# A change to a kernel

A Trainium2 kernel in raw Bass. Each change is traced through the code before it is run; then its result is given, and at the end why.

## The inputs

From the reference program:

~~~python
D_MODEL = 1024
BATCH = 1
SEQ = 256
DEPTH = 1
CHUNK = 64
PLE_DIM = 256
HEAD_DIM = 64
SWA_HEADS = 8
SWA_KV_HEADS = 2
SWA_GROUP = SWA_HEADS // SWA_KV_HEADS
WINDOW = 128
SWA_BLOCK = WINDOW
FOX_HEADS = 8
FOX_BLOCK = 128
D_FF = 4 * D_MODEL
N_BRANCH = 2
RMS_EPS = 1e-6
SWA_Q = SWA_HEADS * HEAD_DIM
SWA_KV = SWA_KV_HEADS * HEAD_DIM
FOX_W = FOX_HEADS * HEAD_DIM
GATE_W = N_BRANCH * D_MODEL
SPLIT_POINTS = tuple(np.cumsum([SWA_Q, SWA_KV, SWA_KV, FOX_W, FOX_W, FOX_W, FOX_HEADS]).tolist())
D_IN = SPLIT_POINTS[-1] + GATE_W
N_HEADS_A = 8
HEAD_DIM_A = 64
ROT_DIM = HEAD_DIM_A // 4
ROPE_THETA = 500000.0
N_HEADS_IDX = 8
HEAD_DIM_IDX = 64
TOPK_MAX = 256
Q_BLOCK = 128
N_HEADS_R = 4
HEAD_DIM_RK = 128
HEAD_DIM_RV = 256
RET_CHUNK = 128
RET_THETA = 10000.0
D_FF_2 = 2816
NORM_EPS = 1e-6
NEG = -1e30
D_IN_2 = sum(SPLIT_SIZES)
_drawn_inputs = setup_inputs
def setup_inputs(seed=0):
    out = dict(first_inputs(seed))
    for name, value in second_inputs(seed + 1).items():
        if name != "x":
            out[name + "_2"] = value
    return out
def setup_inputs(seed=0):
    import zlib
    import numpy as np
    out = dict(_drawn_inputs(seed))
    spreads = {}
    factors = {'g_mix': 6.805,
     'swa_sinks': 8.0,
     'g_mlp': 3.138,
     'g_ple': 132.809,
     'g_final': 2.716,
     'b_ada_2': 4.975,
     'norm1_w_2': 8.0,
     'gn_w_2': 8.0,
     'norm2_w_2': 8.0,
     'final_norm_w_2': 24.104}
    for name, (base, spread) in spreads.items():
        noise = np.random.default_rng([zlib.crc32(name.encode()), seed]).standard_normal(out[name].shape)
        drawn = base * np.exp(spread * noise) if base else spread * noise
        out[name] = __import__('jax').numpy.asarray(drawn.astype(out[name].dtype))
    for name, factor in factors.items():
        out[name] = (out[name] * factor).astype(out[name].dtype)
    return out
~~~

## The kernel

This version passes the check below. Parts that the changes do not touch are left out, as marked.

~~~python
from contextlib import ExitStack
import numpy as np
import concourse.bass as bass
from concourse import mybir
P = 128
F32 = mybir.dt.float32
F32R = mybir.dt.float32r
BF16 = mybir.dt.bfloat16
ALU = mybir.AluOpType
ACT = mybir.ActivationFunctionType
AX = mybir.AxisListType
SEQ = 256
TILES = SEQ // P
D = 1024
KT = D // P
HD = 64
HEADS = 8
# ... lines 18 to 27 left out
KEYS = P + SEQ
TILE_KEYS = [(0, P), (P, KEYS)]
# ... lines 30 to 39 left out
C_CAUSAL = C_SWA + KEYS
C_UPPER = C_CAUSAL + KEYS
# ... lines 42 to 46 left out
C_COLS = C_SLOPE + HEADS // 2
def constants():
# ... lines 49 to 57 left out
    c[:, C_SLOPE:C_COLS] = 2.0 ** (2 * np.arange(HEADS // 2)[None, :] + 1 + q // HD)
# ... lines 59 to 66 left out
    decay = np.zeros((P, R_HEADS, KEYS), np.float64)
# ... lines 68 to 73 left out
    decay = (decay * R_DK ** -0.5).astype(np.float32).reshape(P, R_HEADS * KEYS)
    return c, decay
SIGNALS = {
# ... lines 77 to 98 left out
    "pt_done": "PE: probabilities transposed", "pt_copied": "ACT: their copy", "pv_done": "PE: heads' outputs",
    "aT_hi": "ACT: pairs of heads, upper halves", "aT_lo": "DVE: pairs of heads, lower halves",
# ... lines 101 to 112 left out
    "ffn_minor": "ACT: copies of the minor products of a chunk's gate and up part", "ffn_sums": "DVE: a chunk's gate (odd counts) and up part (even) out of their banks", "ffn_tanh": "ACT: tanh(gate / 2)", "ffn_silu": "DVE: twice silu", "ffn_hid": "DVE: twice the hidden units",     "ffn_hi": "ACT: upper halves", "ffn_lo": "DVE: lower halves", "ffn_out": "PE: the output's banks", "out_gated": "DVE: units of w_out times the gate's columns", "down_gated": "DVE: units of w_ffn_down times the gate's columns", "y_scaled": "ACT: parts of the output scaled",
# ... lines 114 to 132 left out
def build(nc, x, p, g_mix, w_in, b_forget, swa_sinks, w_br_swa, w_br_fox, w_mix_out, g_mlp, w_ff1, w_ff2,
# ... lines 134 to 138 left out
    def wide(w, kt):
        return w.rearrange("(k p) (h n) -> p k h n", p=P, n=512)[:, kt, :, :]
# ... lines 141 to 211 left out
    with ExitStack() as ctx:
# ... lines 213 to 215 left out
        def sem(name):
            return sems[name]
# ... lines 218 to 223 left out
        sT_hi, sT_lo = sT[:, :, 0, :], sT[:, :, 1, :]
        h = sb("h", [P, TILES, D])
        nat = sb("nat", [P, 2, TILES, 512])
# ... lines 227 to 229 left out
        selected = sb("selected", [P, KEYS])
        one_row = sb("one_row", [P, 64])
        halves = sb("halves", [P, 32])
        cum = sb("cum", [HEADS, KEYS])
        root_row = sb("root_row", [P, 2, SEQ])
        cum_dram = nc.dram_tensor("forget_sums", (HEADS, KEYS), F32, kind="Internal").ap()
# ... lines 236 to 243 left out
        causal = cst[:, C_CAUSAL:C_CAUSAL + KEYS]
        distance = cst[:, C_SWA:C_SWA + KEYS]
# ... lines 246 to 268 left out
        lf = sm(2 * HEADS).rearrange("p (t n) -> p t n", t=2)
# ... lines 270 to 280 left out
        grstd = sm(8).rearrange("p (r t) -> p r t", r=4)
        gshift = sm(8).rearrange("p (r t) -> p r t", r=4)
        def z(c0, *dims):
            n = int(np.prod(dims))
            assert c0 + n <= Z.shape[1]
            v = Z[:, c0:c0 + n]
            if len(dims) == 2:
                v = v.rearrange("p (a b) -> p a b", a=dims[0])
            if len(dims) == 3:
                v = v.rearrange("p (a b c) -> p a b c", a=dims[0], b=dims[1])
            assert len(dims) <= 3
# ... lines 292 to 297 stand in the diff
        qbT = z(4224, 4, SEQ)
        kb_pad = z(5248, 4, 2, SEQ)
        vb_pad = z(7296, TILES, 17 * HD)
        gates = z(9472, TILES, 2, D)
        forget = z(13568, HEADS, KEYS)
        ada_acc = z(0, 6 * D)
        ada_raw = z(6 * D, 4, 1536)
        p_sb = z(6 * D + 6144, TILES, SEQ)
        pg = z(8 * D, TILES, D)
        g_row = z(12800, D)
        pp0 = z(6 * D, 512)
# ... lines 309 to 312 left out
        score = z(3072, KEYS)
        work = z(3456, KEYS)
        decay = z(1536, R_HEADS, KEYS)
        qsT = z(3840, 4, SEQ)
        ks_pad = z(4864, 4, 2, SEQ)
        vs_pad = z(6912, TILES, 17 * HD)
# ... lines 319 to 331 left out
        B = ctx.enter_context(nc.psum_tensor("B", [P, 8, 512], F32))
# ... lines 333 to 396 left out
        def _(pool):
# ... lines 398 to 407 left out
            zero(va_pad[:, :, :])
            zero(kb_pad[:, :, :, :])
            zero(vb_pad[:, :, :])
# ... lines 411 to 427 left out
            with pool.Fori(1, KT) as kt:
                for q in range(4):
                    pool.wait_ge(sem("ada_used"), kt * 4 + (q - 3))
                    pool.dma_start(ada_raw[:, q, :], wa[:, bass.ds(kt, 1), 1536 * q:1536 * (q + 1)].rearrange("p k n -> p (k n)")).then_inc(sem(f"ada_in{q}"), 16)
# ... lines 432 to 455 left out
            zero(vs_pad[:, :, :])
# ... lines 457 to 467 left out
        def _(act):
            done = [0]
            def split_hi(u, n, landed_at, used_at):
# ... lines 471 to 476 left out
                nc.scalar.activation(w_hi[:, u % SPLIT, :, 0:n], raw[:, st.slot[u], :, 0:n], ACT.Copy).then_inc(hi_done, 1)
# ... lines 478 to 482 left out
            def wide_hi(banks, dst, kt0, scale=None, bias=None):
                for i, b in enumerate(banks):
                    act.wait_ge(sem("wt_done"), wt[0] + 1)
                    for kk in range(2):
                        kt = kt0 + 2 * i + kk
                        src = B[:, b, kk * SEQ:(kk + 1) * SEQ]
                        if scale is None:
                            if kk == 0:
                                last = nc.scalar.activation(dst[:, kt:kt + 2, :], B[:, b, :].rearrange("p (k n) -> p k n", k=2), ACT.Copy)
                        elif bias is None:
                            last = nc.scalar.activation(dst[:, kt, :], src, ACT.Copy, scale=vec[:, scale + kt:scale + kt + 1])
                        else:
                            last = nc.scalar.activation(dst[:, kt, :], src, ACT.Identity, scale=scale[:, kt:kt + 1], bias=bias[:, kt:kt + 1])
# ... lines 496 to 503 left out
                    if squared_so_far[0]:
                        act.wait_ge(sem("squares"), squared_so_far[0])
                    nc.scalar.activation(junk[:, :], src[:, t, 512 * half:512 * half + 512], ACT.Square, scale=D ** -0.5,
                                         accum_out=sq[:, k, half, t:t + 1]).then_inc(sem("squares"), 1)
                    squared_so_far[0] += 1
            def head_exp(n, swa):
                act.wait_ge(sem("rmin_done"), n + 1)
                for t, (k0, k1) in enumerate(TILE_KEYS):
                    last = nc.scalar.activation(prob[:, n % 2, k0:k1], prob[:, n % 2, k0:k1], ACT.Exp, scale=-1.0,
                                                bias=rmin[:, n, t:t + 1], accum_out=psum_e[:, n, t:t + 1])
                if swa:
                    last = nc.scalar.activation(esink[:, n, :], rmin[:, n, :], ACT.Exp, bias=sink[:, n:n + 1])
# ... lines 516 to 524 stand in the diff
            def to_nat(k, t, src, scale, dst=None):
                return nc.scalar.activation(nat[:, k % 2, t, 0:512] if dst is None else dst, src, ACT.Copy, scale=scale)
            act.dma_start(cst[:, C_IDENT:C_IDENT + P], consts[:, C_IDENT:C_IDENT + P]).then_inc(sem("ident_in"), 16)
            act.dma_start(vrows[0:8, :], g_mix[0].rearrange("(k p) -> k p", p=P)).then_inc(sem("g_mix_in"), 16)
            act.wait_ge(sem("vec_T"), 1)
            nc.scalar.activation(vec[:, 0:8], B[:, 7, 0:8], ACT.Copy).then_inc(sem("vec_done"), 1)
            act.wait_ge(sem("vec_done"), 1)
            for kk, (bank, x_half) in enumerate(((2, sem("x_hi")), (6, sem("wt_hi")))):
                act.wait_ge((sem("x_T"), sem("wt_done"))[kk], 1)
                nc.scalar.activation(xT_hi[:, kk, :], B[:, bank, 0:SEQ], ACT.Copy,
                                     scale=vec[:, V_GMIX + kk:V_GMIX + kk + 1]).then_inc(x_half, 1)
                if kk == 0:
                    act.wait_ge(sem("first_in"), 16)
                    nc.scalar.activation(w_hi[:, 0, 0, :], raw[:, 0, 0, :], ACT.Copy).then_inc(sem("first_hi"), 1)
            wt[0] = 1
            act.wait_ge(landed[0], 16)
            nc.scalar.activation(w_hi[:, 0, 1, :], raw[:, 0, 1, :], ACT.Copy).then_inc(hi_done, 1)
# ... lines 542 to 544 left out
            for kk, upper_half in enumerate((sem("second_hi"), hi_done)):
                nc.scalar.activation(w_hi[:, 1, kk, :], raw[:, st.slot[1], kk, :], ACT.Copy).then_inc(upper_half, 1)
# ... lines 547 to 556 left out
            for c in range(5):
                split_to(4 * c + 3 + AHEAD)
                if c == 1:
                    act.wait_ge(sem("roots_out"), 1)
                    for i, factor in enumerate((1.0, -HD ** -0.5)):
                        last = nc.scalar.activation(root_row[:, i, :], B[:, 6, 0:SEQ], ACT.Copy, scale=factor)
                    last.then_inc(sem("root_rows"), 1)
                    act.wait_ge(sem("vec_T"), 2)
                    nc.scalar.activation(vec[:, 8:], B[:, 7, 8:V_ROWS], ACT.Copy).then_inc(sem("vec_done"), 1)
                act.wait_ge(units_used, 4 * c + 4)
                if 2 <= c < 4:
# ... lines 568 to 570 left out
                    for b, bank in enumerate(((0, 6), (2, 4))[c - 2]):
                        nc.scalar.activation(nat[:, 0, b, :].rearrange("p (k n) -> p k n", k=2), B[:, bank:bank + 2, SEQ:2 * SEQ], ACT.Copy)\
# ... lines 573 to 576 left out
                for t in range(TILES):
                    bank = B[:, 2 * (c % 2) + t, :]
                    r = rstd[:, 0, t:t + 1]
                    if c == 1:
                        for dup in range(2):
                            to_nat(1, t, bank[:, 0:P].rearrange("p (g d) -> p g d", g=2), r,
                                   nat[:, 1, t, 0:2 * P].rearrange("p (g u d) -> p g u d", g=2, u=2)[:, :, dup, :])
                        to_nat(1, t, bank[:, P:2 * P].rearrange("p (h d) -> p h d", d=HD), r, values(va_pad)[:, t, :, :])
                        last = to_nat(1, t, bank[:, 2 * P:4 * P].rearrange("p (h d) -> p h d", d=HD), r, values(vb_pad)[:, t, 0:4, :])
                    elif c == 4:
                        to_nat(0, t, bank[:, 2 * P:2 * P + 8], r, fz[:, t, :])
                        last = to_nat(0, t, bank[:, 0:2 * P].rearrange("p (h d) -> p h d", d=HD), r, values(vb_pad)[:, t, 4:8, :])
# ... lines 589 to 591 left out
            for n in range(2 * HEADS + 4):
# ... lines 593 to 602 left out
                if n == 0:
                    act.wait_ge(sem("f_logit"), 1)
                    nc.scalar.activation(fa, fz, ACT.Abs).then_inc(sem("f_act"), 1)
                    act.wait_ge(sem("f_act"), 1)
                    nc.scalar.activation(fa, fa, ACT.Exp, scale=-1.0).then_inc(sem("f_act"), 1)
                    act.wait_ge(sem("f_act"), 2)
                    nc.scalar.activation(fa, fa, ACT.Ln, bias=1.0).then_inc(sem("f_act"), 1)
                if n == 1:
                    act.wait_ge(sem("cum_done"), 1)
                    nc.scalar.activation(cum[:, :], B[0:HEADS, 7, 0:KEYS], ACT.Copy).then_inc(sem("cum_out"), 1)
                if 0 <= n - 2 < 16:
# ... lines 614 to 621 stand in the diff
            wide_hi((0, 1), xT_hi, 4)
            split_to(U_MO + 6 + AHEAD)
            wide_hi((4, 5), sT_hi, 0, V_GMLP)
            split_to(U_MO + 7 + AHEAD)
            nc.scalar.activation(ctmp, vec[:, V_C:V_C + 8], ACT.Tanh, scale=0.5).then_inc(sem("c_tanh"), 1)
            split_to(U_FF + AHEAD)
            wide_hi((6, 7), sT_hi, 4, V_GMLP)
            for half in range(2):
                squares(1, half, sem("h_done"), 2 * half + 1)
            split_to(U_FF + 1 + AHEAD)
            def hidden_minor(j_done, chunks):
                for b in range(2):
# ... lines 634 to 637 left out
                    nc.scalar.activation(nat[:, 0, b, :].rearrange("p (k n) -> p k n", k=2), B[:, 2 * b:2 * b + 2, SEQ:2 * SEQ], ACT.Copy)\
                        .then_inc(sem("hid_minor"), 1)
            def relu2(count):
                for b in range(2):
                    act.wait_ge(sem("hid_sums"), count - 1 + b)
                    nc.scalar.activation(nat[:, 0, b, :], nat[:, 0, b, :], ACT.Relu).then_inc(sem("relu"), 1)
            def square(count):
                for b in range(2):
                    act.wait_ge(sem("relu"), count - 1 + b)
                    nc.scalar.activation(nat[:, 1, b, :], nat[:, 0, b, :], ACT.Square).then_inc(sem("squared"), 1)
            def hidden_hi(b, count):
                act.wait_ge(sem("squared"), count)
                nc.scalar.activation(xT_hi[:, 2 * b:2 * b + 2, :], nat[:, 1, b, :].rearrange("p (k n) -> p k n", k=2),
                                     ACT.Copy).then_inc(sem("hid_hi"), 1)
            split_to(U_FF + 3 + AHEAD)
            for b in range(2):
# ... lines 654 to 657 left out
                nc.scalar.activation(nat[:, 0, b, :], B[:, 2 + b, :], ACT.Relu).then_inc(sem("relu"), 1)
# ... lines 659 to 661 left out
            with act.Fori(1, FF_CHUNKS) as j:
                def loop_split(r):
# ... lines 664 to 666 left out
                    nc.scalar.activation(w_hi[:, u % SPLIT, :, :], raw[:, st.slot[u], :, :], ACT.Copy).then_inc(hi_done, 1)
# ... lines 668 to 682 left out
            nc.scalar.activation(xT_hi[:, 4:6, :], B[:, 0, :].rearrange("p (k n) -> p k n", k=2), ACT.Copy).then_inc(sem("pT_hi"), 1)
            split_to(U_FFE + 3 + AHEAD)
            wide_hi((4, 5), sT_hi, 0, V_GPLE)
            split_to(U_PG + 2)
            wide_hi((6, 7), sT_hi, 4, V_GPLE)
            act.wait_ge(units_used, U_PP + 2)
            nc.scalar.activation(pp0, B[:, 0, :], ACT.Copy).then_inc(sem("pp0_done"), 1)
# ... lines 690 to 702 left out
            nc.scalar.activation(ada_rows, B[:, 0, :], ACT.Copy).then_inc(sem("ada_rows_out"), 1)
# ... lines 704 to 742 left out
            for q in range(60):
# ... lines 744 to 746 left out
                if q == 1:
                    act.wait_ge(sem("gate_sum"), 1)
                    nc.scalar.activation(gate_rows, B[:, 4, :], ACT.Copy).then_inc(sem("gate_rows_out"), 1)
                    act.wait_ge(sem("ada_rows_2"), 1)
                    act.wait_ge(sem("ada_rows_in"), 16)
                    nc.scalar.activation(ada_rows, B[:, 5, :], ACT.Copy).then_inc(sem("ada_rows_out"), 1)
                if q % 4 == 3:
# ... lines 754 to 756 left out
                    for t in range(TILES):
                        bank = B[:, 2 * (c % 2) + t, :]
                        if c == 0:
                            to_nat(0, t, bank[:, 0:SEQ], HD ** -0.5, nat[:, 0, t, SEQ:2 * SEQ])
                            for dup in range(2):
                                to_nat(1, t, bank[:, SEQ:SEQ + HD], 1.0, nat[:, 1, t, dup * HD:(dup + 1) * HD])
                            last = to_nat(1, t, bank[:, SEQ + HD:SEQ + HD + 8], HEADS ** -0.5, iw[:, t, :])
                        elif c == 1:
                            last = to_nat(0, t, bank[:, 0:SEQ], HD ** -0.5, nat[:, 0, t, 0:SEQ])
                        elif c in (2, 3, 5, 6):
                            last = to_nat({2: 0, 3: 1, 5: 0, 6: 1}[c], t, bank, -HD ** -0.5 if c == 2 else 1.0)
                        elif c == 4:
                            act.wait_ge(sem("pads_zero"), 7)
                            last = to_nat(0, t, bank.rearrange("p (h d) -> p h d", d=HD), 1.0, values(vs_pad)[:, t, :, :])
# ... lines 771 to 774 left out
                        else:
                            if c == 11 and t == 0:
                                act.wait_ge(sem("aT_lo"), 12)
                            last = nc.scalar.activation(gates2[(c - 11) // 2, (c - 11) % 2][:, t, :], bank, ACT.Tanh, scale=0.5)
                    last.then_inc(sem("evac"), 1)
                if 13 <= q < 21:
                    i = q - 13
                    act.wait_ge(sem("index_done"), i + 1)
                    if i >= 2:
                        act.wait_ge(sem("index_sum"), i - 1)
                    nc.scalar.activation(prob[:, i % 2, :], B[:, 4 + i % 2, 0:KEYS], ACT.Relu).then_inc(sem("index_relu"), 1)
                if 35 <= q < 43:
# ... lines 787 to 794 stand in the diff
                    if i >= 2:
                        act.wait_ge(sem("y_gated"), 2 * i - 2)
                    for t in range(TILES):
                        last = nc.scalar.activation(nat[:, i % 2, t, 0:R_DV], B[:, 6 + i % 2, t * R_DV:(t + 1) * R_DV], ACT.Identity,
                                                    scale=grstd[:, i, t:t + 1], bias=gshift[:, i, t:t + 1])
                    last.then_inc(sem("og_done"), 1)
            wide_hi((4, 5), xT_hi, 0, V_GN)
            wide_hi((6, 7), xT_hi, 4, V_GN)
            split_to(U_WO)
            wide_hi((2, 3), sT_hi, 0)
            split_to(U_WO + 1 + AHEAD)
            wide_hi((0, 1), sT_hi, 4)
# ... lines 807 to 819 left out
            def ffn_hi(par, count):
                act.wait_ge(sem("ffn_hid"), count)
                nc.scalar.activation(sT_hi[:, 2 * par:2 * par + 2, :], ffn_hid[:, par, :].rearrange("p (k n) -> p k n", k=2),
                                     ACT.Copy).then_inc(sem("ffn_hi"), 1)
            def ffn_minor(par, count, used):
                act.wait_ge(sem("first_bank"), count)
                for i, v in enumerate((ffn_gate, ffn_hid)):
                    if i:
                        act.wait_ge(units_used, used)
                    nc.scalar.activation(v[:, par, :].rearrange("p (k n) -> p k n", k=2), B[:, 2 * i:2 * i + 2, SEQ:2 * SEQ], ACT.Copy)\
# ... lines 830 to 837 left out
            def ffn_two_chunks(i, last):
                def ffn_split(q):
# ... lines 840 to 846 left out
                    nc.scalar.activation(w_hi[:, u % SPLIT, :, :], raw[:, st.slot[u], :, :], ACT.Copy).then_inc(hi_done, 1)
# ... lines 848 to 858 left out
            def scale_out(i, t, c0, n, at):
                nc.scalar.activation(h[:, t, c0:c0 + n], temp[:, i, at:at + n], ACT.Copy, scale=rstd[:, 6, t:t + 1]).then_inc(sem("y_scaled"), 1)
# ... lines 861 to 875 left out
        def _(dve):
# ... lines 877 to 882 left out
            def split_to(u_last):
                for u in range(done[0], u_last + 1):
                    dve.wait_ge(hi_done, u + 1)
                    n = spans(u)
                    nc.vector.tensor_tensor(w_lo[:, u % SPLIT, :, 0:n], raw[:, st.slot[u], :, 0:n],
                                            w_hi[:, u % SPLIT, :, 0:n].bitcast(F32), ALU.subtract).then_inc(lo_done, 1)
                done[0] = max(done[0], u_last + 1)
            wt = [0]
            def wide_lo(banks, hi, lo, kt0, scale=None):
                for i, b in enumerate(banks):
                    dve.wait_ge(sem("wt_hi"), wt[0] + 1)
                    k = kt0 + 2 * i
                    if scale is None:
                        last = nc.vector.tensor_tensor(lo[:, k:k + 2, :], B[:, b, :].rearrange("p (k n) -> p k n", k=2),
                                                       hi[:, k:k + 2, :].bitcast(F32), ALU.subtract)
                    else:
                        for kt in (k, k + 1):
                            last = nc.vector.scalar_tensor_tensor(lo[:, kt, :], B[:, b, (kt - k) * SEQ:(kt - k + 1) * SEQ],
                                                                  vec[:, scale + kt:scale + kt + 1], hi[:, kt, :].bitcast(F32),
                                                                  ALU.mult, ALU.subtract)
# ... lines 903 to 937 left out
                    dve.wait_ge(sem("pt_done"), n - 1)
                for t, (k0, k1) in enumerate(TILE_KEYS):
                    last = nc.vector.tensor_tensor_reduce(prob[:, n % 2, k0:k1], B[:, 4 + n % 2, k0:k1], table[:, k0:k1], slope, floor,
                                                          ALU.add, ALU.min, rmin[:, n, t:t + 1])
                last.then_inc(sem("rmin_done"), 1)
            def head_norm(n, swa):
                dve.wait_ge(sem("exp_done"), n + 1)
                if swa:
                    link(nc.vector.tensor_tensor(psum_e[:, n, :], psum_e[:, n, :], esink[:, n, :], ALU.add))
                link(nc.vector.reciprocal(rden[:, n, :], psum_e[:, n, :]))
                for t, (k0, k1) in enumerate(TILE_KEYS):
                    last = nc.vector.tensor_scalar(prob[:, n % 2, k0:k1], prob[:, n % 2, k0:k1], rden[:, n, t:t + 1], None, ALU.mult)
                last.then_inc(sem("probs_done"), 1)
            def head_out_lo(m, kt):
                dve.wait_ge(sem("aT_hi"), m + 1)
                nc.vector.tensor_tensor(sT_lo[:, kt, :], B[:, 7, (m % 2) * SEQ:(m % 2 + 1) * SEQ],
                                        sT_hi[:, kt, :].bitcast(F32), ALU.subtract).then_inc(sem("aT_lo"), 1)
            def mask_tables(i):
                dve.wait_ge(sem("bias_in"), 16)
                diagonal = forget[:, i:i + 2, :].rearrange("p h (a b) -> p h a b", b=P)[:, :, 0:3:2, :]
                mask = causal[:, None, 0:P].to_broadcast([P, 2, P])
                nc.vector.tensor_tensor(diagonal, diagonal, mask[:, :, None, :].to_broadcast([P, 2, 2, P]), ALU.add).then_inc(sem("bias_table"), 1)
            nc.vector.memset(one_row[:, :], 0.0).then_inc(sem("zeros"), 1)
            dve.wait_ge(sem("zeros"), 1)
            nc.vector.memset(one_row[:, 31:32], 1.0)
            nc.vector.memset(halves[:, :], 0.5)
            nc.vector.memset(ones, 1.0).then_inc(sem("ones"), 1)
            dve.wait_ge(sem("vec_done"), 1)
            for kk, (x_upper, x_lower, upper_half, lower_half) in enumerate(((sem("x_hi"), sem("x_lo"), sem("first_hi"), sem("first_lo")),
                                                                             (sem("wt_hi"), sem("wt_lo"), hi_done, lo_done))):
                dve.wait_ge(x_upper, 1)
                nc.vector.scalar_tensor_tensor(xT_lo[:, kk, :], B[:, (2, 6)[kk], 0:SEQ], vec[:, V_GMIX + kk:V_GMIX + kk + 1],
                                               xT_hi[:, kk, :].bitcast(F32), ALU.mult, ALU.subtract).then_inc(x_lower, 1)
                dve.wait_ge(upper_half, 1)
                nc.vector.tensor_tensor(w_lo[:, 0, kk, :], raw[:, 0, kk, :], w_hi[:, 0, kk, :].bitcast(F32),
                                        ALU.subtract).then_inc(lower_half, 1)
# ... lines 974 to 976 left out
            for kk, (upper_half, lower_half) in enumerate(((sem("second_hi"), sem("second_lo")), (hi_done, lo_done))):
                dve.wait_ge(upper_half, 1 + kk)
                nc.vector.tensor_tensor(w_lo[:, 1, kk, :], raw[:, st.slot[1], kk, :], w_hi[:, 1, kk, :].bitcast(F32),
                                        ALU.subtract).then_inc(lower_half, 1)
# ... lines 981 to 993 left out
            def qk_columns(chunk, banks, dst, root, units=None):
                for b, bank in enumerate(banks):
                    v = nat[:, 0, b, :].rearrange("p (k n) -> p k n", k=2)
# ... lines 997 to 1024 left out
            for t in range(TILES):
                last = nc.vector.tensor_tensor(fz[:, t, :], fz[:, t, :], bf, ALU.add)
            last.then_inc(sem("f_logit"), 1)
            for n in range(2 * HEADS + 4):
                if n == 0:
                    dve.wait_ge(sem("f_act"), 3)
                    nc.vector.scalar_tensor_tensor(lf, fz, 0.0, fa, ALU.min, ALU.subtract).then_inc(sem("log_f"), 1)
                if n < HEADS:
                    head_min(n, distance, 2.0 ** -(n + 1), nsink[:, n:n + 1])
                elif n < 16:
                    dve.wait_ge(sem("bias_table"), (n - HEADS) // 2 + 1)
                    head_min(n, forget[:, n - HEADS, :])
# ... lines 1037 to 1044 stand in the diff
                for t in range(TILES):
                    v = gates[:, t, g, 512 * half:512 * half + 512]
                    nc.vector.scalar_tensor_tensor(v, v, 1.0, B[:, bank + t, :], ALU.add, ALU.mult).then_inc(sem("gated"), 1)
            def merge(half, count):
                for t in range(TILES):
                    dve.wait_ge(sem("gated"), count + t + 1)
                    nc.vector.tensor_tensor(nat[:, half, t, :], gates[:, t, 0, 512 * half:512 * half + 512],
                                            gates[:, t, 1, 512 * half:512 * half + 512], ALU.add).then_inc(sem("mixed_done"), 1)
            def add_h(t, half, bank, factor=1.0):
                v = h[:, t, 512 * half:512 * half + 512]
                nc.vector.scalar_tensor_tensor(v, B[:, bank, :], factor, v, ALU.mult, ALU.add).then_inc(sem("h_done"), 1)
# ... lines 1056 to 1077 left out
            wide_lo((4, 5), sT_hi, sT_lo, 0, V_GMLP)
# ... lines 1079 to 1087 left out
            wide_lo((6, 7), sT_hi, sT_lo, 4, V_GMLP)
# ... lines 1089 to 1099 left out
            def hidden_lo(i, count):
                    dve.wait_ge(sem("hid_hi"), count)
                    nc.vector.tensor_tensor(xT_lo[:, 2 * i:2 * i + 2, :], nat[:, 1, i, :].rearrange("p (k n) -> p k n", k=2),
                                            xT_hi[:, 2 * i:2 * i + 2, :].bitcast(F32), ALU.subtract).then_inc(sem("hid_lo"), 1)
            def hidden_sums(count):
                for b in range(2):
                    v = nat[:, 0, b, :].rearrange("p (k n) -> p k n", k=2)
# ... lines 1107 to 1110 left out
            with dve.Fori(1, FF_CHUNKS) as j:
# ... lines 1112 to 1114 left out
                for r in range(AHEAD, 8 + AHEAD):
                    u = U_FFL + r
                    dve.wait_ge(hi_done, j * 8 + (u - 7))
                    nc.vector.tensor_tensor(w_lo[:, u % SPLIT, :, :], raw[:, st.slot[u], :, :],
                                            w_hi[:, u % SPLIT, :, :].bitcast(F32), ALU.subtract).then_inc(lo_done, 1)
# ... lines 1120 to 1132 left out
            nc.vector.tensor_tensor(xT_lo[:, 4:6, :], B[:, 0, :].rearrange("p (k n) -> p k n", k=2), xT_hi[:, 4:6, :].bitcast(F32),
                                    ALU.subtract).then_inc(sem("pT_lo"), 1)
# ... lines 1135 to 1142 left out
            wide_lo((4, 5), sT_hi, sT_lo, 0, V_GPLE)
            split_to(U_PG + 2)
            wide_lo((6, 7), sT_hi, sT_lo, 4, V_GPLE)
# ... lines 1146 to 1182 left out
            def split_modulated(t, kt0, buf, pairs=(0, 1)):
# ... lines 1184 to 1188 left out
                for pair in pairs:
# ... lines 1190 to 1192 left out
                    nc.vector.tensor_tensor(xT_lo[:, k:k + 2, rows], v[:, 2 * pair:2 * pair + 2, :], xT_hi[:, k:k + 2, rows].bitcast(F32),
                                            ALU.subtract).then_inc(sem("affine_lo"), 1)
# ... lines 1195 to 1222 left out
            def rotate(x1, x2, cos, sin, shape):
# ... lines 1224 to 1229 left out
                nc.vector.tensor_tensor(x1, v[0], v[1], ALU.subtract)
                link(nc.vector.tensor_tensor(x2, x2, cos, ALU.mult))
                nc.vector.tensor_tensor(x2, v[2], x2, ALU.add).then_inc(sem("roped"), 1)
            def rope(k, heads):
                v = nat[:, k % 2, :, 0:heads * HD].rearrange("p t (h d) -> p t h d", d=HD)
                tab = [cst[:, c:c + 16].rearrange("p (t d) -> p t d", t=2)[:, :, None, :].to_broadcast([P, 2, heads, 8]) for c in (C_COS_A, C_SIN_A)]
                rotate(v[:, :, :, 0:8], v[:, :, :, 8:16], *tab, (2, heads, 8))
            def rope_full(k):
                v = nat[:, k % 2, :, :].rearrange("p t (h d) -> p t h d", d=R_DK)
# ... lines 1239 to 1241 left out
            ROPE = {8: ((4, HEADS), (5, 2)), 12: ((6, HEADS),), 16: ((7, HEADS),)}
            COPY = {11: (4, iqT, (6, 7), 2), 16: (6, qsT, (6, 7), 2), 28: (8, qrT, (6, 7), 2), 32: (9, krT, (6, 7), 2)}
            COPY_HALVES = {12: (5, ik_pad, (4,), 1, 5), 20: (7, ks_pad, (6, 7), 2, 6)}
            for q in range(60):
# ... lines 1246 to 1280 left out
                if q in TOP_ROUNDS:
                    i = TOP_ROUNDS.index(q)
                    if i == 0:
                        dve.wait_ge(sem("index_sum"), HEADS)
                    src = work if i else score
                    for t, (k0, k1) in enumerate(TILE_KEYS):
                        last = nc.vector.max(top8[:, t, :], src[:, k0:k1])
                    link(last)
                    for t, (k0, k1) in enumerate(TILE_KEYS):
                        last = nc.vector.match_replace(work[:, k0:k1], top8[:, t, :], src[:, k0:k1], TAKEN)
                    link(last)
# ... lines 1292 to 1299 stand in the diff
                        v = gr[:, t, 512 * (c - 10):512 * (c - 9)]
                        nc.vector.scalar_tensor_tensor(v, v, 1.0, B[:, 2 * ((c - 1) % 2) + t, :], ALU.add, ALU.mult).then_inc(sem("gr_done"), 1)
                if q >= 44 and (q - 44) % 3 == 0 and (q - 44) // 3 < R_HEADS:
                    i = (q - 44) // 3
                    dve.wait_ge(sem("decay_in"), 16)
                    dve.wait_ge(sem("kq_done"), i + 1)
                    if i >= 2:
                        dve.wait_ge(sem("av_done"), i - 1)
                    nc.vector.tensor_tensor(prob[:, i % 2, :], B[:, 4 + i % 2, 0:KEYS], decay[:, i, :], ALU.mult).then_inc(sem("decayed"), 1)
                if q >= 46 and (q - 46) % 3 == 0 and (q - 46) // 3 < R_HEADS:
                    i = (q - 46) // 3
# ... lines 1311 to 1323 left out
                if q >= 48 and (q - 48) % 3 == 0 and (q - 48) // 3 < R_HEADS:
                    i = (q - 48) // 3
                    dve.wait_ge(sem("og_done"), i + 1)
                    for t in range(TILES):
                        v = gr[:, t, i * R_DV:(i + 1) * R_DV]
                        nc.vector.tensor_tensor(v, nat[:, i % 2, t, 0:R_DV], v, ALU.mult).then_inc(sem("y_gated"), 1)
# ... lines 1330 to 1335 left out
            def merge2(half, count):
                for t in range(TILES):
                    dve.wait_ge(sem("gated"), count + t + 1)
                    nc.vector.tensor_tensor(nat[:, half, t, :], gates2[0, half][:, t, :], gates2[1, half][:, t, :], ALU.add)\
# ... lines 1340 to 1364 left out
            wide_lo((2, 3), sT_hi, sT_lo, 0)
# ... lines 1366 to 1372 left out
            wide_lo((0, 1), sT_hi, sT_lo, 4)
# ... lines 1374 to 1398 left out
            def ffn_lo(par, count):
                dve.wait_ge(sem("ffn_hi"), count)
                nc.vector.tensor_tensor(sT_lo[:, 2 * par:2 * par + 2, :], ffn_hid[:, par, :].rearrange("p (k n) -> p k n", k=2),
                                        sT_hi[:, 2 * par:2 * par + 2, :].bitcast(F32), ALU.subtract).then_inc(sem("ffn_lo"), 1)
# ... lines 1403 to 1415 left out
            def ffn_two_chunks(i, last):
                def ffn_split(q):
                    u = U_FNL + q
                    dve.wait_ge(hi_done, i * 12 + (u + 1))
                    nc.vector.tensor_tensor(w_lo[:, u % SPLIT, :, :], raw[:, st.slot[u], :, :],
                                            w_hi[:, u % SPLIT, :, :].bitcast(F32), ALU.subtract).then_inc(lo_done, 1)
# ... lines 1422 to 1467 left out
            link(nc.vector.tensor_tensor_reduce(nat[:, 0, 0, 0:SEQ], last_piece, last_piece, 1.0 / D, EPS, ALU.mult, ALU.add, sq_end))
# ... lines 1469 to 1476 left out
        def _(pe):
# ... lines 1478 to 1585 left out
            def unit_wide(u, xh, xl, kt, banks, first, last, closed=None):
                s = u % SPLIT
                for t in range(TILES):
                    rows = slice(t * P, (t + 1) * P)
                    for half in range(2):
                        m = mm3(B[:, banks[t][half], :], xh[:, kt, rows], xl[:, kt, rows], w_hi[:, s, half, :], w_lo[:, s, half, :],
# ... lines 1592 to 1595 left out
                    for kk in range(nk):
                        for t in range(TILES):
                            m = nc.tensor.transpose(B[:, b, kk * SEQ + t * P:kk * SEQ + (t + 1) * P], src(t, 2 * i + kk), ident)
                    m.then_inc(sem(name), 1)
            def head_pt(n):
                pe.wait_ge(sem("probs_done"), n + 1)
                if n:
                    pe.wait_ge(sem("pt_copied"), n)
                for i, (k0, q0) in enumerate(((0, 0), (P, P), (2 * P, 2 * P))):
                    m = nc.tensor.transpose(B[:, 6, i * P:(i + 1) * P], prob[:, n % 2, k0:k0 + P], ident)
                m.then_inc(sem("pt_done"), 1)
# ... lines 1607 to 1620 stand in the diff
                    for odd in range(2):
                        rows = slice(odd * HD, (odd + 1) * HD)
                        m = nc.tensor.matmul(B[:, 4 + odd, k0:k1], qT[rows, t * P:(t + 1) * P], keys[odd][rows, 0:k1 - k0],
                                             start=opens, stop=opens or t == 1)
                m.then_inc(sem(name), 2)
            def ones_products(n):
                for _ in range(n):
                    nc.tensor.matmul(B[:, 1, :], ones_r[:, :], ones_r[:, None, :].to_broadcast([P, 4, P]), start=True, stop=True)
            pe.wait_ge(sem("ones"), 1)
            ones_products(6)
            pe.wait_ge(sem("ident_in"), 16)
# ... lines 1632 to 1637 left out
            for c in range(5):
# ... lines 1639 to 1701 left out
                if c == 1:
                    pe.wait_ge(sem("evac"), 1)
                    transposes((4, 5), lambda t, kk: nat[:, 0, t, kk * P:(kk + 1) * P], "natT_bank")
                if c == 3:
                    pe.wait_ge(sem("evac"), 2)
                    pe.wait_ge(sem("qk_sums"), 2)
                    transposes((6,), lambda t, kk: nat[:, 1, t, kk * P:(kk + 1) * P], "natT_bank")
            for n in range(2 * HEADS + 4):
# ... lines 1710 to 1719 left out
                else:
                    i = n - 16
                    if i == 0:
                        pe.wait_ge(sem("aT_lo"), 4)
                        pe.wait_ge(sem("evac"), 8)
                    if i == 2:
                        pe.wait_ge(sem("evac"), 9)
                    pe.wait_ge(lo_done, u + 1)
                    unit_pair(u, sT_hi, sT_lo, 2 * (i % 2), ((2, 3), (0, 1))[i // 2], i % 2 == 0, i % 2 == 1)
                if n < 16 and n % 2 == 0:
                    if n == 0:
                        pe.wait_ge(sem("natT_copied"), 4)
                    if n >= 2:
                        pe.wait_ge(sem("rmin_done"), n)
                    swa, pair_ = n < HEADS, (n % HEADS) // 2
                    if swa:
# ... lines 1736 to 1749 stand in the diff
                    pe.wait_ge(sem("ones"), 1)
                    for c0 in (0, P):
                        nc.tensor.matmul(B[0:HEADS, 7, c0:c0 + P], lf[:, 0, :], upper, start=True, stop=True)
                    nc.tensor.matmul(B[0:HEADS, 7, SEQ:KEYS], lf[:, 0, :], ones, start=True, stop=False)
                    nc.tensor.matmul(B[0:HEADS, 7, SEQ:KEYS], lf[:, 1, :], upper, start=False, stop=True).then_inc(sem("cum_done"), 1)
                if 0 <= n - 2 < 16:
                    head_pt(n - 2)
            pe.wait_ge(sem("aT_lo"), 8)
            for i in range(4):
                u = U_BR + 4 + i
                pe.wait_ge(lo_done, u + 1)
                unit_pair(u, sT_hi, sT_lo, 4 + 2 * (i % 2), ((4, 5), (6, 7))[i // 2], i % 2 == 0, i % 2 == 1)
                if i == 2:
                    pe.wait_ge(sem("mixed_done"), 2)
                    transposes((2, 3), lambda t, k: nat[:, 0, t, k * P:(k + 1) * P], "wt_done")
            def half_rows(src, half):
                return lambda t, k: src[:, t, half * 512 + k * P:half * 512 + (k + 1) * P]
            for i, (half, kp) in enumerate(SQUARE):
# ... lines 1768 to 1776 left out
                if i == 1:
                    pe.wait_ge(sem("mixed_done"), 4)
                    transposes((0, 1), lambda t, k: nat[:, 1, t, k * P:(k + 1) * P], "wt_done")
# ... lines 1780 to 1782 left out
            for kp in range(4):
# ... lines 1784 to 1786 left out
                unit_T(u, sT_hi, sT_lo, 2 * kp, (2, 3), kp == 0, kp == 3)
# ... lines 1788 to 1822 left out
            for kp in range(4):
                pe.wait_ge(sem("wt_lo"), 12 + (kp + 1 if kp else 2))
                pe.wait_ge(lo_done, U_PG + kp + 1)
                unit_pair(U_PG + kp, sT_hi, sT_lo, 2 * kp, (4, 5), kp == 0, kp == 3)
# ... lines 1827 to 1830 left out
            for kp in range(4):
                pe.wait_ge(lo_done, U_PG + 4 + kp + 1)
                m = unit_rows(U_PG + 4 + kp, sT_hi, sT_lo, 2 * kp, 0, 6, kp == 0, kp == 3)
            m.then_inc(sem("last_first_tile"), 1)
            for kp in range(4):
                unit_rows(U_PG + 4 + kp, sT_hi, sT_lo, 2 * kp, 1, 7, kp == 0, kp == 3).then_inc(units_used, 1)
# ... lines 1837 to 1864 left out
            for q in range(4, 60):
# ... lines 1866 to 1873 left out
                if q in NAT_T:
# ... lines 1875 to 1881 left out
                    transposes(banks, lambda t, kk: nat[:, k % 2, t, kk * P:(kk + 1) * P], "natT_bank", nk)
# ... lines 1883 to 1885 left out
                if 13 <= q < 21 and (q - 13) % 2 == 0:
                    i = q - 13
                    if i == 0:
                        pe.wait_ge(sem("natT_copied"), 6)
                        pe.wait_ge(sem("mod_2"), 1)
                    if i >= 2:
                        pe.wait_ge(sem("index_relu"), i)
                    pair_scores(i, iqT[:, i // 2, :], [ik_pad[:, 0, odd, :] for odd in range(2)], True, "index_done")
                if 33 <= q < 41 and (q - 33) % 2 == 0:
                    n = q - 17
                    if n == 16:
                        pe.wait_ge(sem("index_relu"), HEADS)
                        pe.wait_ge(sem("natT_copied"), 8)
                    else:
# ... lines 1900 to 1907 stand in the diff
                    head_pt(q - 19)
                if q >= 44 and (q - 44) % 3 == 0 and (q - 44) // 3 < R_HEADS:
                    i = (q - 44) // 3
                    pe.wait_ge(sem("exp_done"), 24)
                    if i >= 2:
                        pe.wait_ge(sem("decayed"), i - 1)
                    nc.tensor.matmul(B[:, 4 + i % 2, 0:SEQ], krT[:, i, 0:P], qrT[:, i, :], start=True, stop=True)
                    nc.tensor.matmul(B[:, 4 + i % 2, SEQ:KEYS], krT[:, i, P:SEQ], qrT[:, i, P:SEQ], start=True, stop=True)\
                        .then_inc(sem("kq_done"), 1)
                if q >= 46 and (q - 46) % 3 == 0 and (q - 46) // 3 < R_HEADS:
                    i = (q - 46) // 3
                    pe.wait_ge(sem("decayed"), i + 1)
                    if i == 0:
                        pe.wait_ge(sem("aT_lo"), 12)
# ... lines 1922 to 1928 left out
                    nc.tensor.matmul(o[:, R_DV:2 * R_DV], w[:, SEQ:KEYS], v1, start=False, stop=True).then_inc(sem("av_done"), 1)
# ... lines 1930 to 1934 left out
            for i in range(4):
# ... lines 1936 to 1939 left out
                unit_pair(u, sT_hi, sT_lo, 2 * (i % 2), ((2, 3), (0, 1))[i // 2], i % 2 == 0, i % 2 == 1)
            for i in range(8):
# ... lines 1942 to 1946 left out
                if i == 6:
                    pe.wait_ge(sem("mixed_done"), 6)
                    transposes((2, 3), lambda t, k: nat[:, 0, t, k * P:(k + 1) * P], "wt_done")
            for i, (half, kp) in enumerate(SQUARE[0:4]):
# ... lines 1951 to 1953 left out
                unit_pair(U_WO + i, sT_hi, sT_lo, 2 * kp, (4 + 2 * half, 5 + 2 * half), kp == 0, False)
                if i == 1:
                    pe.wait_ge(sem("mixed_done"), 8)
                    transposes((0, 1), lambda t, k: nat[:, 1, t, k * P:(k + 1) * P], "wt_done")
            for t in range(TILES):
                for i, (half, kp) in enumerate(SQUARE[4:8], 4):
# ... lines 1960 to 1968 left out
                    m = unit_rows(u, sT_hi, sT_lo, 2 * kp, t, 4 + 2 * half + t, False, kp == 3)
# ... lines 1970 to 1990 left out
            def two_chunks(i, opens, last=False):
                for half in range(2):
                    for e in range(6):
# ... lines 1994 to 1999 left out
                        else:
                            unit_wide(u, sT_hi, sT_lo, 2 * half + e - 4, acc, opens and half == 0 and e == 4, False,
# ... lines 2002 to 2008 left out
            for t in range(TILES):
                rows = slice(t * P, (t + 1) * P)
                for half in range(2):
                    own = t == 1 and half == 1
                    for piece in range(2 if own else 1):
                        n = SEQ if own else 2 * SEQ
                        cols = slice(SEQ * piece, SEQ * piece + n)
                        for e in range(2):
                            k = (U_FNE + e) % SPLIT
                            o = B[:, piece if own else acc[t][half], 0:n]
                            if t == 0 and half == 0 and e == 1:
                                pe.wait_ge(hi_done, U_FNE + 2)
                                nc.tensor.matmul(o, sT_hi[:, e, rows], w_hi[:, k, half, cols], start=False, stop=False)
                                nc.tensor.matmul(o, sT_lo[:, e, rows], w_hi[:, k, half, cols], start=False, stop=False)
                                pe.wait_ge(lo_done, U_FNE + 2)
                                m = nc.tensor.matmul(o, sT_hi[:, e, rows], w_lo[:, k, half, cols], start=False, stop=True)
                                continue
                            m = mm3(o, sT_hi[:, e, rows], sT_lo[:, e, rows], w_hi[:, k, half, cols],
# ... lines 2027 to 2047 left out
~~~

## The check

Each version is built for the chip and then run in the instruction-level simulator with its race detector on. The run must end, and the outputs must be finite and agree with the reference within bounds. A version can fail by a data race, a semaphore race, a deadlock, NaN or inf, wrong values, a read of memory that it has not written, or a refusal by the build. The simulator fills memory that was never written with NaN and refuses most reads of bytes that still belong to an earlier tile. The race detector takes semaphore waits and drains, with what follows from them, as order. Queue order serves between TensorE's matmuls and transposes, except in the row-tile case below; on another engine it does not order a compute instruction's write after an earlier compute instruction's read, whatever the distance. It also counts as data races, when nothing orders them, two engines on one PSUM bank and 32-partition quadrant, reads included; two matmuls from different row tiles of one tiling mode into one bank and quadrant; and two Pool instructions in which different Q7 cores both read or both write the same 16 partitions, the cores being counted from each operand's start partition. A wait on an engine's compute instruction covers its earlier compute instructions. Most reads of SBUF or PSUM bytes last written under another tensor's name are refused, padding included.

## Change 1, to the kernel above

~~~diff
--- before.py
+++ after.py
@@ -292,6 +292,8 @@
             return v
         prob = z(0, 2, KEYS)
         probT = z(768, 2, KEYS)
+        def transposed_probs(n):
+            return probT[:, n % 2, :] if n // 2 % 2 == 0 else nat[:, 1, n % 2, 0:KEYS]
         qaT = z(1536, 4, SEQ)
         ka_pad = z(2560, 2, 2, SEQ)
         va_pad = z(3584, TILES, 5 * HD)
@@ -516,9 +518,9 @@
                 last.then_inc(sem("exp_done"), 1)
             def head_pt(n):
                 act.wait_ge(sem("pt_done"), n + 1)
-                if n >= 2:
-                    act.wait_ge(sem("pv_done"), n - 1)
-                nc.scalar.activation(probT[:, n % 2, :], B[:, 6, 0:KEYS], ACT.Copy).then_inc(sem("pt_copied"), 1)
+                if n >= 4:
+                    act.wait_ge(sem("pv_done"), n // 2 * 2 - 2)
+                nc.scalar.activation(transposed_probs(n), B[:, 6, 0:KEYS], ACT.Copy).then_inc(sem("pt_copied"), 1)
             def head_out_hi(m, kt):
                 act.wait_ge(sem("pv_done"), 2 * m + 2)
                 nc.scalar.activation(sT_hi[:, kt, :], B[:, 7, (m % 2) * SEQ:(m % 2 + 1) * SEQ], ACT.Copy).then_inc(sem("aT_hi"), 1)
@@ -614,8 +616,9 @@
                     head_pt(n - 2)
                 if n < 16:
                     head_exp(n, n < HEADS)
-                if 4 <= n < 20 and n % 2 == 0:
-                    head_out_hi(n // 2 - 2, n // 2 - 2)
+                if n in (6, 10, 14, 18):
+                    for m in (n // 2 - 3, n // 2 - 2):
+                        head_out_hi(m, m)
             split_to(U_MO + 1)
             wide_hi((2, 3), xT_hi, 0)
             split_to(U_MO + 1 + AHEAD)
@@ -787,8 +790,9 @@
                     head_pt(q - 19)
                 if 33 <= q < 41:
                     head_exp(q - 17, False)
-                if q in (37, 39, 41, 43):
-                    head_out_hi((q - 37) // 2 + 8, (q - 37) // 2)
+                if q in (39, 43):
+                    for kt in ((q - 39) // 2, (q - 37) // 2):
+                        head_out_hi(kt + 8, kt)
                 if q >= 47 and (q - 47) % 3 == 0 and (q - 47) // 3 < R_HEADS:
                     i = (q - 47) // 3
                     act.wait_ge(sem("gshift"), i + 1)
@@ -1037,8 +1041,9 @@
                 split_to(20 + n + AHEAD)
                 if n < 16:
                     head_norm(n, n < HEADS)
-                if n >= 4 and n % 2 == 0 and n < 20:
-                    head_out_lo(n // 2 - 2, n // 2 - 2)
+                if n in (6, 10, 14, 18):
+                    for m in (n // 2 - 3, n // 2 - 2):
+                        head_out_lo(m, m)
                 if n >= HEADS - 1 and n % 2 == 1 and n < 2 * HEADS - 1:
                     mask_tables(n - HEADS + 1)
             def gate_branch(g, half, bank):
@@ -1292,8 +1297,9 @@
                 if q == 31:
                     link(nc.vector.tensor_scalar(work, work, TAKEN / 2, BIG, ALU.is_gt, ALU.mult))
                     nc.vector.tensor_tensor(selected[:, :], work, causal, ALU.max).then_inc(sem("selected"), 1)
-                if q in (37, 39, 41, 43):
-                    head_out_lo((q - 37) // 2 + 8, (q - 37) // 2)
+                if q in (39, 43):
+                    for kt in ((q - 39) // 2, (q - 37) // 2):
+                        head_out_lo(kt + 8, kt)
                 if q in (40, 44):
                     dve.wait_ge(sem("evac"), 9 + c)
                     for t in range(TILES):
@@ -1607,14 +1613,14 @@
             def pair_pv(n, pad, hvs):
                 pe.wait_ge(sem("pt_copied"), n + 2)
                 m_ = n // 2
-                if m_ >= 1:
+                if m_ >= 2 and m_ % 2 == 0:
                     pe.wait_ge(sem("aT_lo"), m_)
                 f0 = (m_ % 2) * SEQ
                 for t, (q0, p0, p1) in enumerate(((0, 0, SEQ), (P, SEQ, KEYS))):
                     for odd in range(2):
                         c0 = HD + 2 * HD * hvs[odd]
                         m = nc.tensor.matmul(B[odd * HD:(odd + 1) * HD, 7, f0 + q0:f0 + SEQ], pad[:, t, c0:c0 + HD],
-                                             probT[:, odd, p0:p1], start=t == 0, stop=t == 1)
+                                             transposed_probs(n + odd)[:, p0:p1], start=t == 0, stop=t == 1)
                 m.then_inc(sem("pv_done"), 2)
             def pair_scores(n, qT, keys, opens, name):
                 for t, (k0, k1) in enumerate(TILE_KEYS):
@@ -1736,14 +1742,14 @@
                         pair_scores(n, qaT[:, pair_, :], [ka_pad[:, n // 4, odd, :] for odd in range(2)], True, "scores_done")
                     else:
                         pair_scores(n, qbT[:, pair_, :], [kb_pad[:, pair_, 0, :] for odd in range(2)], True, "scores_done")
-                if n >= 4 and n % 2 == 0:
-                    k = n - 4
-                    if k == 0:
+                if n in (6, 10, 14, 18):
+                    if n == 6:
                         pe.wait_ge(sem("cum_out"), 1)
-                    if k < HEADS:
-                        pair_pv(k, va_pad, (k // 4, k // 4))
-                    else:
-                        pair_pv(k, vb_pad, (k - HEADS, k - HEADS + 1))
+                    for k in (n - 6, n - 4):
+                        if k < HEADS:
+                            pair_pv(k, va_pad, (k // 4, k // 4))
+                        else:
+                            pair_pv(k, vb_pad, (k - HEADS, k - HEADS + 1))
                 if n == 1:
                     pe.wait_ge(sem("log_f"), 1)
                     pe.wait_ge(sem("consts_in"), 16)
@@ -1900,8 +1906,9 @@
                         pe.wait_ge(sem("rmin_done"), n)
                     pair_ = (n % HEADS) // 2
                     pair_scores(n, qsT[:, pair_, :], [ks_pad[:, pair_, odd, :] for odd in range(2)], True, "scores_done")
-                if 37 <= q < 45 and (q - 37) % 2 == 0:
-                    pair_pv(q - 21, vs_pad, (q - 37, q - 36))
+                if q in (39, 43):
+                    for k in (q - 39, q - 37):
+                        pair_pv(16 + k, vs_pad, (k, k + 1))
                 if 35 <= q < 43:
                     if q == 35:
                         pe.wait_ge(sem("natT_copied"), 10)
~~~

### Trace

1. Hunks in order.
 - `transposed_probs(n)`: heads with n//2 even use `probT[:, n % 2, :]`, the others `nat[:, 1, n % 2, 0:KEYS]`.
 - ACT `head_pt`: the `pv_done` wait starts at n = 4 with value `n // 2 * 2 - 2`, and the destination changes.
 - ACT loops: `head_out_hi` runs two pairs at n = 6, 10, 14, 18 and at q = 39, 43.
 - DVE loops: `head_out_lo` runs at the same indices.
 - PE `pair_pv`: the `aT_lo` wait is kept only for even m_ ≥ 2, and the moving operand changes.
 - PE loops: two `pair_pv` calls at n = 6, 10, 14, 18 and at q = 39, 43. They write PSUM bank 7, columns 0:256 for even m_ and 256:512 for odd m_, over all 128 partitions.

2. New buffer, shape and type. `nat[:, 1, n % 2, 0:KEYS]` is [P, 384], the shape of `probT[:, n % 2, :]`. The DVE subtractions apply `.bitcast(F32)` to the split tiles and never to `nat` or `Z` views, which indicates that both are plain F32. `nat` is already read from SBUF by PE transposes. Every PV slice (0:256 and 256:384) lies inside the 384 columns that ACT writes.

3. Is `nat[:, 1]` still in use when head 2 writes it? Its earlier content is the c == 1 evacuation, transposed at c == 3 into bank 6. ACT's copy waits `pt_done` ≥ 3, and that PE instruction comes after those transposes, so the wait covers them. DVE's `merge(1, ...)` comes after the loop, where `head_out_lo(7)` has waited on `aT_hi`, which waited on `pv_done` 16. In the second part head 18 writes at q = 37. The `krT` transposes (k = 9, `COPY` at 32) precede `pt_done` 19 on PE. The retention write to `nat[:, 1]` at q = 50 follows ACT's wait for `pv_done` 24 at q = 43. All of these uses are ordered.

4. Buffer reuse counts. `pv_done` is 2m+2 after pair m. Head 4 waits for 2, so pair 0 has finished with `probT`. Head 6 waits for 4, so pair 1 has finished with `nat`. Head 8 waits for 6, head 15 for 12, head 20 for 18 (pair 8), and head 22 for 20 (pair 9). Each count covers the previous user of its buffer.

5. Can the waits form a cycle?
 - n = 6 on PE: `pair_pv(2)` waits `pt_copied` 4, which ACT gives at n = 5. Then `head_pt(4)` gives `pt_done` 5.
 - n = 6 on ACT: `head_pt(4)` needs `pv_done` 2, already issued. `head_exp(6)` needs `rmin_done` 7, given by DVE at n = 6. Then come `head_out_hi(0)` and `head_out_hi(1)`.
 - n = 10 on PE: m_ = 2 waits `aT_lo` 2, given by DVE at n = 6. At n = 14, m_ = 4 waits 4; at n = 18, m_ = 6 waits 6.
 - The branch unit at n = 16 waits `aT_lo` 4, reached at n = 10.
 - q = 39 needs `aT_lo` 8 and `pt_copied` 20, the latter from ACT at q = 38. q = 43 needs `aT_lo` 10. `aT_lo` 12 is reached at q = 43, before its consumers at q = 46 and 47.
 
 No cycle appears.

6. Bank 7: the old code had `if m_ >= 1: pe.wait_ge(sem("aT_lo"), m_)`, so pair m waited until pair m-1 had been read by both ACT and DVE. The new odd pair does not wait. Its columns differ from the even pair's, but the bank and quadrants are the same. The Trainium skill's PSUM page says that engines touching one bank and 32-partition quadrant collide even at disjoint columns. Does something else keep ACT's read of the even pair after the odd pair's matmuls?

7. Trip n = 6. PE's order is `pair_pv(0)`, `pair_pv(2)`, `head_pt(4)`. ACT's order is `head_pt(4)`, `head_exp(6)`, `head_out_hi(0)`. ACT's `act.wait_ge(sem("pt_done"), n + 1)`, here 5, is met by a transpose issued after both pairs, and a wait covers that engine's earlier instructions. ACT's bank 7 read therefore follows pair 1's writes, and DVE's read follows through `aT_hi`. Trips 10 and 14 are closed the same way by `pt_done` 9 and 13.

8. Trip n = 18. The condition `0 <= n - 2 < 16` gives 16 < 16, which is false, so neither PE nor ACT runs `head_pt`. `if n < 16` also skips `head_exp`. ACT goes to `head_out_hi(6, 6)`, whose only wait is `act.wait_ge(sem("pv_done"), 2 * m + 2)` = 14. Pair 6 raises `pv_done` to 14, and ACT then reads `B[:, 7, 0:256]`.
 On PE, `pair_pv(14, ...)` follows directly. It waits `pt_copied` 16, which ACT gave at n = 17, and m_ = 7 is odd, so there is no `aT_lo` wait. It writes `B[0:64, 7, 256:512]` and `B[64:128, 7, 256:512]`. Its increment to 16 is awaited only by `head_out_hi(7, 7)`, after the first read was issued.

9. Could ACT's omitted lines early in this iteration supply the order? A split waits for PE units that used a slot before; such units are issued no later than this iteration's unit product, which precedes its PV matmuls. The printed `pv_done` wait is thus the last relevant one, and it stops one pair short. DVE's `head_out_lo(6, 6)` waits only `aT_hi` 7 and also reads columns 0:256 of bank 7, equally unordered with pair 7's matmuls.

10. Second part. At q = 39, ACT's `head_pt(20)` waits `pt_done` 21, which PE issues after pairs 8 and 9, so this trip is ordered. At q = 43, `35 <= q < 43` excludes `head_pt`. `head_out_hi(10, 2)` waits `pv_done` 22 while `pair_pv(22)` (m_ = 11) has no `aT_lo` wait. The same overlap recurs.

11. Weighing. Buffers, counts and progress hold up. The unordered bank 7 access at n = 18 exists on every schedule as missing order, since no chain joins ACT's and DVE's reads of pair 6 to PE's writes of pair 7. It is met before the repeat at q = 43, and the values may even come out right in the simulator. The forecast is a data race of the PSUM-bank kind, PE writing against ACT (and DVE) reading bank 7.

Verdict before the run: it fails with a data race (chance of passing: 4 in 100).

### Result

The version failed with a data race.

~~~text
PsumBankConflict: PSUM bank conflict (core 0): DVE READ(B) and the earlier Activation READ(B) both use PSUM bank 7, partitions 0-31, and nothing orders them: the earlier instruction is Activation instruction #102 and engine DVE is only synchronized with Activation instructions through #101.
Prior Instruction I-930 : ACT Activation wait:S[pv_done]>=4 out=[dt.float32r@sT_set+512:[[4096, 128], [1, 256]]] in=[dt.float32@B_set+3840:[[4096, 128], [1, 256]], 0, 1, 0] func=ActivationFunctionType.Copy  update:S[aT_hi]++1
Current Instruction I-2221 : DVE TensorTensor wait:S[aT_hi]>=1 out=[dt.float32r@sT_set+256:[[4096, 128], [1, 256]]] in=[dt.float32@B_set+3584:[[4096, 128], [1, 256]], dt.float32@sT_set:[[4096, 128], [1, 256]]] op=AluOpType.subtract  update:S[aT_lo]++1
~~~

## Trying a fix

The prior instruction waits `pv_done` >= 4 and reads B at 3840 = 7 * 512 + 256: ACT's `head_out_hi(1, 1)`. The current one waits `aT_hi` >= 1 and reads at 3584: DVE's `head_out_lo(0, 0)`. That count covers ACT through #101, pair 0's copy, while #102 may be reading the same bank. The change's adjacent `head_out_hi` calls bring this about; previously PE's `aT_lo` wait kept pair 1 behind DVE's read. DVE must await both copies before its first read. Steps 8 and 10 found a second gap: at n = 18 and q = 43 ACT reads the even pair while PE may write the odd one. ACT must await both products. Rounding both helpers' counts up to the whole group mends every group and keeps the batching.

~~~diff
--- before.py
+++ after.py
@@ -523,5 +523,5 @@
                 nc.scalar.activation(transposed_probs(n), B[:, 6, 0:KEYS], ACT.Copy).then_inc(sem("pt_copied"), 1)
             def head_out_hi(m, kt):
-                act.wait_ge(sem("pv_done"), 2 * m + 2)
+                act.wait_ge(sem("pv_done"), m // 2 * 4 + 4)
                 nc.scalar.activation(sT_hi[:, kt, :], B[:, 7, (m % 2) * SEQ:(m % 2 + 1) * SEQ], ACT.Copy).then_inc(sem("aT_hi"), 1)
             def to_nat(k, t, src, scale, dst=None):
@@ -954,5 +954,5 @@
                 last.then_inc(sem("probs_done"), 1)
             def head_out_lo(m, kt):
-                dve.wait_ge(sem("aT_hi"), m + 1)
+                dve.wait_ge(sem("aT_hi"), m // 2 * 2 + 2)
                 nc.vector.tensor_tensor(sT_lo[:, kt, :], B[:, 7, (m % 2) * SEQ:(m % 2 + 1) * SEQ],
                                         sT_hi[:, kt, :].bitcast(F32), ALU.subtract).then_inc(sem("aT_lo"), 1)
~~~

Bank 7 now passes in turn: PE finishes two pairs, ACT copies both, DVE reads both, and the next even pair waits for `aT_lo`. The counts are 4, 8, 12, 16, 20, 24 for `pv_done` and 2 to 12 for `aT_hi`. No cycle is added: PE's odd pair needs only `pt_copied`, and ACT's second copy needs nothing from DVE's first read. The remaining risk is an unprinted user of `nat[:, 1]`. Chance of passing: 90 in 100.

The patched version passed the check.

The run confirms that the patch clears the reported conflict; by the code the raised `aT_hi` count does that, and the raised `pv_done` count mends the gap at n = 18 and q = 43; the patched version was not run on a chip. No run tested either hunk alone. "DVE must await both copies" is too strong: ACT's second copy could instead wait for DVE's first read. "ACT must await both products" is too strong as well: at n = 18 and q = 43, where no `head_pt` runs, PE's odd pair could instead wait for the even pair's reads, with DVE's first read waiting for the first copy alone, as before the change. The patch cures the fault, keeps the batching, and gives up the overlap of copies, reads and products inside a group. No other place needs mending.

## Why change 1 failed

The deciding rule is that two engines may not use one bank and quadrant unordered, reads included; the task's check and the Trainium skill's PSUM page both state it. Before the change, `if m_ >= 1:` with its `aT_lo` wait ordered the odd pairs too.

Results on a chip can be wrong too: that page measured ScalarE reads against VectorE reads raising `PSUM_COLLISION` with wrong data, disjoint columns included.

The trace in hindsight. The trace reached the outcome by another pair: PE's matmuls against reads at n = 18, while the reported pair is two reads at n = 6. Step 6 quoted the removed wait and the bank rule, which decide the case, but asked only about PE's writes.

Step 7 is false in "Trips 10 and 14 are closed the same way": `pt_done` orders only the reads after PE's writes. At n = 6, where the run failed, and equally at n = 10 and 14 (not run), DVE's first read waits for `aT_hi` 1, 3 or 5 and leaves ACT's second read unordered.

Step 8's "awaited only by" is too narrow, without effect on its argument: `head_pt(18)` also waits for `pv_done` 16, later, at q = 37.

Step 10 is false in "so this trip is ordered": at q = 39 `head_out_lo(8, 0)` waits for `aT_hi` 9, leaving `head_out_hi(9, 1)` unordered (not run).

Step 11 is false in "PE writing against ACT (and DVE)": the reported pair is ACT and DVE, both reading.

Step 9's account of the splits rests on left-out lines. The n = 18 fault was not reported by the failing run. The patched version lacks it, since `m // 2 * 4 + 4` makes ACT wait for `pv_done` 16.

To carry over. When a change batches PSUM pairs and thins a wait between them, check every pair of engines on each bank and quadrant, including one engine's second read against the other's first read, not only writes against reads.
